# A change to a kernel

A Trainium2 kernel in raw Bass. Each change is traced through the code before it is run; then its result is given, and at the end why.

## The inputs

From the reference program:

~~~python
D_MODEL = 1024
BATCH = 1
SEQ = 256
DEPTH = 1
D_MIX = D_MODEL
D_CONV = D_MIX // 2
D_RET = D_MIX - D_CONV
N_RET_HEADS = 4
RET_HEAD_DIM = D_RET // N_RET_HEADS
CONV_WIDTH = 31
CHUNK = 128
D_FF = ((8 * D_MODEL // 3 + 255) // 256) * 256
D_PLE = 256
ROPE_BASE = 10000.0
EPS = 1e-6
D_IN = 2 * D_CONV + 4 * D_RET
GRID_W = 64
MEM_LEN = 256
HG_HEADS = 8
HG_DIM = 128
HG_WIDTH = HG_HEADS * HG_DIM
HG_CHUNK = 64
NA_HEADS = 8
NA_DIM = 64
NA_WIDTH = NA_HEADS * NA_DIM
NA_KH = 8
NA_KW = 16
CA_HEADS = 4
CA_DIM = 128
CA_WIDTH = CA_HEADS * CA_DIM
N_BRANCH = 3
D_FF_2 = 2816
CONV_W = 3
F_FLOOR = 1e-12
MASK_NEG = -1e30
IN_SIZES = (HG_WIDTH,) * 5 + (NA_WIDTH,) * 3 + (CA_WIDTH,) + (D_MODEL,) * N_BRANCH
IN_COLS = sum(IN_SIZES)
_drawn_inputs = setup_inputs
def setup_inputs(seed=0):
    out = dict(first_inputs(seed))
    for name, value in second_inputs(seed + 1).items():
        if name != "x":
            out[name + "_2"] = value
    return out
def setup_inputs(seed=0):
    import zlib
    import numpy as np
    out = dict(_drawn_inputs(seed))
    spreads = {}
    factors = {'mix_pre_norm': 4.206,
     'conv_dw_b': 4.367,
     'conv_ln_w': 7.924,
     'conv_ln_b': 8.0,
     'mix_post_norm': 7.139,
     'ffn_pre_norm': 7.204,
     'ffn_post_norm': 8.0,
     'ple_post_norm': 27.666,
     'norm_mix_2': 8.0,
     'hg_gnorm_2': 8.0,
     'na_rpb_2': 33.574,
     'mem_norm_2': 21.428,
     'norm_ffn_2': 19.438,
     'conv_b_2': 39.753,
     'norm_final_2': 21.562}
    for name, (base, spread) in spreads.items():
        noise = np.random.default_rng([zlib.crc32(name.encode()), seed]).standard_normal(out[name].shape)
        drawn = base * np.exp(spread * noise) if base else spread * noise
        out[name] = __import__('jax').numpy.asarray(drawn.astype(out[name].dtype))
    for name, factor in factors.items():
        out[name] = (out[name] * factor).astype(out[name].dtype)
    return out
~~~

## The kernel

This version passes the check below. Parts that the changes do not touch are left out, as marked.

~~~python
from contextlib import ExitStack
import numpy as np
import concourse.bass as bass
from concourse import mybir
P = 128
D = 1024
S = 256
KT = D // P
DC = 512
DFF = 2816
FT = DFF // P
CW = 31
PACKED = (1, 2, 3)
# ... lines 14 to 18 left out
NA = 8
CA = 4
RET = 4
RAW = 3
UNITS = 4
UB = 8
SBUF_WORDS = 52912
ARENA_KIB = 84
PJ = 3
ALU = mybir.AluOpType
ACT = mybir.ActivationFunctionType
F32 = mybir.dt.float32
R32 = mybir.dt.float32r
# ... lines 32 to 40 stand in the diff
    ("ff", 0, 22, 16, "dve"), ("down", 0, 1, 8 * FT, "acc"), ("down_x", 0, 4, 0, "dve"),
    ("ple", 0, 1, 64, "acc"), ("memv", 0, 2, 16, "act"), ("ple_x", 0, 4, 0, "dve"),
    ("hq", 0, 4, 16, "act"), ("hff", 0, 4, 16, "act"), ("hfb", 0, 4, 16, "act"), ("hi", 0, 4, 16, "act"),
# ... lines 44 to 66 left out
        before = [m for m in RING if m < n and b in filled_banks(m) + read_banks(m)]
# ... lines 68 to 70 left out
NBLOCKS = FIRST_BLOCK[-1]
NSLOTS = NBLOCKS // 16
# ... lines 73 to 75 left out
def fill_step(n):
    return STEP[FIRST_BLOCK[n + 1]]
# ... lines 78 to 99 left out
SQ_BEFORE = {name: sum(c for _, c in STATS[:n]) for n, (name, _) in enumerate(STATS)}
VEC_SIZES = [("dw_w", 4 * CW), ("dw_b", 4), ("ln_w", 4), ("ln_b", 4), ("lb", 16), ("gnorm", 1),
             ("dw_p", len(PACKED) * 4 * PACKS), ("conv_w", 3 * 44), ("conv_b", 44)]
VEC = {}
# ... lines 104 to 118 stand in the diff
LEVELS = [1, 2, 4, 8, 16, 32, 64]
MASKED = 5
NCONST = NPARAM + MASKED * 32
def lo_count(u, who):
    return sum(1 for e in LO_ENGINE[:u + 1] if e == who)
def ahead_target(n):
    return min(NUNITS, FIRST_BLOCK[n] // UB + UNITS)
def split_target(n):
    return min(NUNITS, (FIRST_BLOCK[n + 1] - 1) // UB + UNITS)
def behind_target(n):
# ... lines 129 to 135 stand in the diff
            return ctx.enter_context(nc.sbuf_tensor(name, [P] + shape, F32))
        def sem(name):
            return ctx.enter_context(nc.semaphore(name))
# ... lines 139 to 141 left out
        def place(name, shape, dt=F32, offset=None):
            size = int(np.prod(shape)) * 4
            if offset is None:
                offset = top[0]
                top[0] += (size + 31) // 32 * 32
            assert offset + size <= base + 4 * SBUF_WORDS, (name, offset + size - base)
            return nc.alloc_sbuf_tensor_at(name, [P] + shape, dt, offset=offset)
        w_hi = place("w_hi", [UNITS, UB, P], R32)
        w_lo = place("w_lo", [UNITS, UB, P], R32)
# ... lines 151 to 154 left out
        raw = place("raw", [RAW, 16, P])
# ... lines 156 to 158 left out
        vec = place("vec", [NVEC])
        con = place("con", [NCONST])
        rstd = place("rstd", [2 * S])
        part = place("part", [len(HALVED), 4])
        std = place("std", [S])
        sums = place("sums", [3, len(TOKEN_NORMS)])
        eps = place("eps", [1])
        spare = place("spare", [16])
        gate_tmp = place("gate_tmp", [2, 2, S])
        prod_tmp = place("prod_tmp", [2, S])
        mem_k = place("mem_k", [CA, S])
# ... lines 170 to 179 stand in the diff
        k_raw = at(13, "k_raw", RET, S)
        v_ret = at(17, "v_ret", 2, DC)
        g_ret = at(21, "g_ret", RET, S)
# ... lines 183 to 187 left out
        rope = at(49, "rope", 2, S)
# ... lines 189 to 191 left out
        mem = at(25, "mem", 2, D)
# ... lines 193 to 197 left out
        gain = {name: at(kib, "gain_" + name, D)
# ... lines 199 to 226 left out
        y_tok = y[:].rearrange("p a s -> p (a s)").rearrange("p (t d) -> p t d", t=2)
        q_tok = sq[:].rearrange("p a s -> p (a s)").rearrange("p (t d) -> p t d", t=2)
        squares = gate_tmp[:].rearrange("p a b s -> p (a b s)")
        ring = ctx.enter_context(nc.psum_tensor("ring", [P, PJ + 1, 2, S], F32))
        pj = [ring[:, i] for i in range(PJ)]
        st = ring[:, PJ].rearrange("p a s -> p (a s)")
        acc = ctx.enter_context(nc.psum_tensor("acc", [P, 2, D], F32))
        acc4 = acc[:].rearrange("p t (b a s) -> p (t b) a s", b=2, a=2)
        sc = [acc[:, i // 2, 512 * (i % 2):512 * (i % 2) + 512] for i in range(4)]
        mix_keys = sem("mix_keys")
        load_x = [sem(f"load_x{i}") for i in range(2)]
        load_ident = sem("load_ident")
        load_params = sem("load_params")
        load_mem = sem("load_mem")
        load_gain = {name: sem("load_gain_" + name) for name in GAINS}
        load_side = sem("load_side")
        slot_ready = [sem(f"slot_ready{i}") for i in range(RAW)]
        hi_ready = sem("hi_ready")
        lo_ready = {"dve": sem("lo_ready_dve"), "pool": sem("lo_ready_pool")}
        pe_step = sem("pe_step")
# ... lines 247 to 259 left out
        dev_ready = sem("dev_ready")
        e_ready = sem("e_ready")
        t_full = sem("t_full")
        t_turned = sem("t_turned")
        t_hi = sem("t_hi")
# ... lines 265 to 270 left out
        freed = {"act": sem("freed_act"), "dve": sem("freed_dve")}
        gate_done = sem("gate_done")
# ... lines 273 to 277 left out
        x_ready = sem("x_ready")
        x_half = sem("x_half")
        acc_half = sem("acc_half")
# ... lines 281 to 287 stand in the diff
        conv_loaded = sem("conv_loaded")
        w_conv_ready = sem("w_conv_ready")
        packed_conv = sem("packed_conv")
# ... lines 291 to 338 left out
        def mat(name, i=0):
            c = CONST[name] + i * P
            return con[:, c:c + P]
        def fi(name, j=0):
            return INDEX[(name, j)]
        def bank(name, j):
            b = read_banks(fi(name, j))[0]
            return acc4[:, b - PJ - 1] if b > PJ else ring[:, b]
# ... lines 347 to 367 left out
        def gate_slot(name, j):
            return (freed_count(fi(name, j), "dve") - 1) % 2
        def wait_gate_slot(eng, name, j):
            d = freed_count(fi(name, j), "dve") - 1
            if d >= 2:
                eng.wait_ge(freed["dve"], d - 1)
        def wait_read(eng, name, j):
            n = fi(name, j)
            eng.wait_ge(freed[FILLS[n][3]], freed_count(n, FILLS[n][3]))
# ... lines 377 to 396 left out
        def as_f32(v):
            return v.bitcast(F32)
        def partners(first, b):
            n = first.shape[-1] * (first.shape[1] if len(first.shape) == 3 else 1)
            return bass.AP(tensor=first.tensor, offset=first.offset,
                           ap=[first.ap[0], [2 * b, n // (2 * b)], [HG * S + b, 2], [1, b]])
        block = ctx.enter_context(nc.Block())
        @block.sync
        def _(sp):
# ... lines 406 to 417 stand in the diff
                        if c:
                            sp.wait_ge(lo_ready[who], c)
                if n == FIRST_BLOCK[fi("mhg", 1)] // 16:
                    sp.wait_ge(toep_row, 16)
                    sp.wait_ge(level_ready, 1 + len(LEVELS))
                    for half in range(2):
                        for hd in range(NA):
                            off = (hd * 15 + 5 - half) * P
                            src = bass.AP(tensor=toep.tensor, offset=toep.offset + off, ap=[[1, 64], [P, 6], [1, 64]])
# ... lines 427 to 436 stand in the diff
                    sp.dma_start(rope[:], rope_tab).then_inc(load_side, 16)
                    sp.dma_start(decay[:], decay_tab).then_inc(load_side, 16)
# ... lines 439 to 445 stand in the diff
                if n == 9:
                    sp.wait_ge(conv_stored, 16)
                    for a in range(TAPS):
                        rows = bass.AP(tensor=uconv.tensor, offset=uconv.offset + a,
                                       ap=[[CW + 1 + S, 32], [32 * (CW + 1 + S), len(PACKED) * 4], [1, UW]])
                        sp.dma_start(u4[32 * a:32 * a + 32], rows).then_inc(conv_loaded, 16)
                if n == FIRST_BLOCK[fi("wout")] // 16 + 2:
                    sp.wait_ge(sc_done, SC_RO + RET)
                    sp.dma_start(p_in[:], pt).then_inc(load_ple, 16)
                    sp.dma_start(w_ple[:], wproj).then_inc(load_ple, 16)
                if n == FIRST_BLOCK[fi("wout")] // 16 + 3:
                    sp.wait_ge(packed_conv, len(PACKED))
# ... lines 458 to 470 left out
            for p in range(4):
                tt, half = divmod(p, 2)
# ... lines 473 to 477 left out
        def _(pool):
            chain = [0]
            def link(ins):
                chain[0] += 1
                ins.then_inc(pool_chain, 1)
                return chain[0]
            nc.gpsimd.memset(conv_in[:, :, 0:CW - 1], 0.0).then_inc(pad_ready, 1)
            nc.gpsimd.memset(conv_in[:, :, CW - 1 + S:], 0.0).then_inc(pad_ready, 1)
            nc.gpsimd.memset(prod_tmp[:, 0, 0:P], 0.0).then_inc(zero_ready, 1)
            pool.wait_ge(zero_ready, 1)
            pool.dma_start(toep, prod_tmp[0:NA * 15, 0, 0:P]).then_inc(toep_zero, 16)
            pool.wait_ge(toep_zero, 16)
            pool.dma_start(toep[:, 48:79], rpb).then_inc(toep_row, 16)
            fed = [0]
            def feed(target):
                for u in range(fed[0], target):
                    if LO_ENGINE[u] == "pool":
                        pool.wait_ge(hi_ready, u + 1)
# ... lines 496 to 501 stand in the diff
            pool.wait_ge(lb_exp, 1)
            for i in range(len(PACKED)):
                c = VEC["dw_p"] + i * 4 * PACKS
                taps = vec[:, c:c + 4 * PACKS].unsqueeze(2).to_broadcast([P, 4 * PACKS, 32])
# ... lines 506 to 509 left out
            for half in range(2):
                feed(ahead_target(fi("mhg", 1 + 2 * half)))
                pool.wait_ge(lo_ready["pool"], lo_count(fed[0] - 1, "pool"))
# ... lines 513 to 520 left out
                pool.wait_ge(toep_sel, half + 1)
            feed(NUNITS)
        @block.scalar
        def _(act):
            A = nc.scalar.activation
            chain = [0]
# ... lines 527 to 533 stand in the diff
                    nc.scalar.copy(w_hi[:, u % UNITS], unit_of_raw(u)).then_inc(hi_ready, 1)
                fed[0] = max(fed[0], target)
            def mean_square(name, tt, src, spare_out):
                n = NORM[name, tt]
                A(spare_out, src, ACT.Square, scale=1.0 / 32.0, accum_out=sums[:, 0, n:n + 1]).then_inc(mean_ready, 1)
            def deviation(name, tt):
                n = NORM[name, tt]
                act.wait_ge(mean_ready, n + 1)
                A(sums[:, 1, n:n + 1], sums[:, 0, n:n + 1], ACT.Sqrt, bias=eps[:, 0:1]).then_inc(dev_ready, 1)
            def sum_squares(stage, name, tt):
                wait_sum(act, stage, tt)
# ... lines 545 to 565 left out
            def turned_hi(stage, k):
                act.wait_ge(t_turned, 4 * TURNS.index(stage) + k + 1)
                nc.scalar.copy(turned_h(stage, k, 0), turned_bank(stage, k)).then_inc(t_hi, 1)
# ... lines 569 to 585 left out
            def wait_fill(name, j, behind=True):
                n = fi(name, j)
                side = n - fi("hi", 0)
                if LEVEL_AFTER.get(side, MASKED) < MASKED:
                    level_keys(LEVEL_AFTER[side])
                feed(split_target(n))
                act.wait_ge(pe_step, fill_step(n))
                if behind:
                    feed(behind_target(n))
            def copy_fill(name, j, dst, func=None, view=None):
                wait_fill(name, j)
                src = bank(name, j)[:]
                if func is None:
                    nc.scalar.copy(dst, src).then_inc(freed["act"], 1)
                else:
# ... lines 601 to 615 stand in the diff
                deviation("mem", tt)
# ... lines 617 to 643 stand in the diff
                A(conv_y[:, j], conv_y[:, j], ACT.Silu, bias=col("ln_b", j), scale=col("ln_w", j)).then_inc(mix_full, 1)
            act.wait_ge(s_ready, RET)
            for g in range(2):
# ... lines 647 to 653 stand in the diff
                A(sq[:, 4 + hd], sc[hd][:, 0:S], ACT.Square).then_inc(ret_squares, 1)
                nc.scalar.copy(o_ret[:, hd], sc[hd][:, 0:S]).then_inc(o_copied, 1)
            act.wait_ge(ret_stat, 1)
            A(rstd[:, 0:S], st[:, 0:S], ACT.Sqrt, bias=eps[:, 0:1]).then_inc(ret_root, 1)
            copy_fill("memk", 0, mem_k[:, 0:2])
            for g in range(2):
                act.wait_ge(ret_full, 2 * g + 2)
                nc.scalar.copy(mix[:, 0, 4 + 2 * g:6 + 2 * g], o_ret[:, 2 * g:2 * g + 2]).then_inc(mix_hi, 1)
            copy_fill("memk", 1, mem_k[:, 2:4])
            prime(ACT.Sqrt)
            def proj_out(k):
                act.wait_ge(proj_done, k + 1)
                nc.scalar.copy(ple_p[:, k // 2, 512 * (k % 2):512 * (k % 2) + 512], flat(bank("proj", k))
                               ).then_inc(freed["act"], 1)
# ... lines 668 to 748 left out
            def spread_far(i):
# ... lines 750 to 753 left out
                for n, bank_ in enumerate(banks):
                    for lo in range(0, P, b):
                        shift = b if lo % (2 * b) == 0 else -b
                        ins = nc.scalar.copy(near(lo, b, shift)[:, heads * n:heads * n + heads],
# ... lines 758 to 851 left out
            for j in range(24):
                if j < 22:
# ... lines 854 to 857 left out
                    for i in range(2):
                        ins = A(gate_tmp[:, j % 2, i], bank("up", j)[:, i], ACT.Identity,
# ... lines 860 to 874 left out
        def _(dve):
            V = nc.vector
            chain = [0]
            def link(ins):
                chain[0] += 1
                ins.then_inc(dve_chain, 1)
                return chain[0]
            def after(n):
                dve.wait_ge(dve_chain, n)
            def over(v, n):
                return v.unsqueeze(1).to_broadcast([P, n, S])
# ... lines 886 to 889 left out
            fed = [0]
            def feed(target):
                for u in range(fed[0], target):
                    if LO_ENGINE[u] == "dve":
                        dve.wait_ge(hi_ready, u + 1)
                        V.tensor_tensor(w_lo[:, u % UNITS], unit_of_raw(u), as_f32(w_hi[:, u % UNITS]),
                                        ALU.subtract).then_inc(lo_ready["dve"], 1)
                fed[0] = max(fed[0], target)
# ... lines 898 to 912 left out
            def sum_scaled(name, tt):
                dve.wait_ge(mean_ready, NORM[name, tt] + 1)
# ... lines 915 to 920 left out
            def x_normed(stage, name, tt, signal):
                dve.wait_ge(x_ready, 2 * SUMS.index(stage) + tt + 1)
                normed(x, name, tt, signal)
            def normed(src, name, tt, signal):
# ... lines 925 to 932 stand in the diff
                if half:
                    wait_sum(dve, stage, 1)
# ... lines 935 to 937 left out
                scale = 0.5 if stage == "wout2" else 1.0
                V.scalar_tensor_tensor(out=x[:, 1, c], in0=acc[:, 1, c], scalar=scale, in1=x[:, 1, c], op0=ALU.mult,
                                       op1=ALU.add).then_inc(x_ready if half else x_half, 1)
# ... lines 941 to 944 left out
            def turned_lo(stage, k):
                dve.wait_ge(t_hi, 4 * TURNS.index(stage) + k + 1)
                V.tensor_tensor(turned_h(stage, k, 1), turned_bank(stage, k), as_f32(turned_h(stage, k, 0)),
                                ALU.subtract).then_inc(freed["dve"], 1)
            def wait_gate(count):
                dve.wait_ge(gate_done, count)
# ... lines 951 to 964 stand in the diff
            seen, tap_of = [0] * 4, [CW if t in PACKED else 0 for t in range(4)]
            def tap(j):
                w = tap_of[j]
                tap_of[j] = w + 1
                src = conv_in[:, j, w:w + S]
# ... lines 970 to 974 left out
                ins = V.scalar_tensor_tensor(out=conv_y[:, j], in0=src, scalar=weight, in1=conv_y[:, j],
                                             op0=ALU.mult, op1=ALU.add)
                if min(tap_of) == CW:
                    ins.then_inc(conv_ready, 1)
                else:
                    seen[j] = link(ins)
            tiles_in = [0]
            def taps(count):
                for _ in range(count):
# ... lines 984 to 1002 stand in the diff
                wait_read(dve, "qk", 2 * i + 1)
                if i:
                    dve.wait_ge(rope_ready, 1)
                V.tensor_tensor(rope_a[:], t[:], over(rope[:, 0], 4), ALU.mult)
                for a, b in ((0, 64), (64, 0)):
                    sin = rope[b:b + 64, 1].unsqueeze(1).to_broadcast([64, 4, S])
                    n = link(V.tensor_tensor(rope_b[a:a + 64], t[b:b + 64], sin, ALU.mult))
                after(n)
                V.tensor_tensor(t[:], rope_a[:], rope_b[:], ALU.add).then_inc(rope_ready, 1)
            for j in range(4):
# ... lines 1013 to 1018 stand in the diff
            after(link(V.reciprocal(lb[:, 2], lb[:, 1])))
            after(link(V.tensor_tensor(lb[:, 3], lb[:, 1], lb[:, 2], ALU.mult)))
            after(link(V.tensor_tensor(lb[:, 4], lb[:, 3], lb[:, 3], ALU.subtract)))
            after(link(V.tensor_scalar(lb[:, 4], lb[:, 4], 0.0, 1.0, ALU.max, ALU.min)))
# ... lines 1023 to 1028 left out
            V.tensor_copy(rstd[:, S:2 * S], st[:, 0:S]).then_inc(stat_read, 1)
            dve.wait_ge(stat_read, STAT["ln_mean"] + 1)
            V.tensor_tensor(conv_y[:], conv_y[:], over(rstd[:, S:2 * S], 4), ALU.subtract).then_inc(conv_ready, 1)
# ... lines 1032 to 1037 stand in the diff
                dve.wait_ge(sc_done, SC_RET + hd + 1)
                V.tensor_tensor(s_ret[:, hd], sc[hd][:, 0:384], decay[:, hd], ALU.mult).then_inc(s_ready, 1)
            def ret_gate(g):
# ... lines 1041 to 1048 left out
                dve.wait_ge(mix_hi, p + 1)
                full = conv_y[:, 2 * p:2 * p + 2] if p < 2 else o_ret[:, 2 * p - 4:2 * p - 2]
                lo_part(mix, full, 2 * p, 2 * p + 2).then_inc(mix_ready, 1)
# ... lines 1052 to 1059 stand in the diff
            feed_behind("memk", 0)
            dve.wait_ge(ret_spread, 1)
            for hd in range(RET):
# ... lines 1063 to 1067 left out
            wait_gain("mix_post")
            wait_gain("ffn_pre")
# ... lines 1070 to 1126 left out
                return link(V.tensor_tensor(y_tok[:, tt], q_tok[:, tt], gain["ple_post"][:], ALU.mult))
# ... lines 1128 to 1312 left out
            half_eps("wout2")
# ... lines 1314 to 1319 left out
            for j in range(24):
                if j < 22:
# ... lines 1322 to 1330 left out
                    for i in range(2):
# ... lines 1332 to 1335 left out
                        ins = V.scalar_tensor_tensor(out=t[:, 0:S - 1], in0=b[:, i, 1:S], scalar=col("conv_w", 88 + ct),
# ... lines 1337 to 1357 left out
            scaled = link(V.tensor_tensor(y_tok[:, 1, near], x[:, 1, near], gain["final"][:, near], ALU.mult))
# ... lines 1359 to 1362 left out
            V.scalar_tensor_tensor(out=y_tok[:, 1, far], in0=x[:, 1, far], scalar=r, in1=gain["final"][:, far],
                                   op0=ALU.mult, op1=ALU.mult).then_inc(out_ready, 1)
        @block.tensor
        def _(pe):
            mm = nc.tensor.matmul
# ... lines 1368 to 1381 left out
            def open_fill(name, j):
                n = fi(name, j)
                for m in earlier_fills(n):
                    if name in WIDE and FILLS[m][0] == name:
                        wait_summed(pe, *FILLS[m][:2])
                    else:
                        pe.wait_ge(freed[FILLS[m][3]], freed_count(m, FILLS[m][3]))
                assert at_block[0] == FIRST_BLOCK[n] or FILLS[n][2] == 0
                return wide(name, j) if name in WIDE else bank(name, j)
            def tile_out(dst, src, kts=KT, ready=None, turn=0):
                for n in range(kts):
                    kt = (n + turn) % kts
                    w = take()
                    if ready is not None:
                        ready(n)
# ... lines 1397 to 1417 stand in the diff
            def wide_pair(name, j, ready):
                b = open_fill(name, j)
# ... lines 1420 to 1428 left out
            def pair(name, j, src, kts=KT, ready=None, turn=0):
                b = open_fill(name, j)
                tile_out(b[:, 0], src, kts, ready if j == 0 else None, turn)
                tile_out(b[:, 1], src, kts, None, turn)
# ... lines 1433 to 1445 left out
            def wait_turned(name, k):
                pe.wait_ge(freed["dve"], freed_count(fi(name + "_x", k), "dve"))
            def h_turned(name):
                def ready(kt):
                    if kt % 4 == 0:
                        wait_turned(name, 2 + kt // 4)
                return ready
            def turn(name, k, src):
                b = flat(open_fill(name + "_x", k))
                tt, q = divmod(k, 2)
                if name in NORMED:
                    pe.wait_ge(t_full, 4 * NORMED.index(name) + k + 1)
                else:
                    pe.wait_ge(x_ready, 2 * SUMS.index(name) + tt + 1)
                for c in range(4):
                    t = (4 * q + c) * P
                    last = nc.tensor.transpose(b[:, c * P:c * P + P], src[:, tt, t:t + P], mat("ident"))
                last.then_inc(t_turned, 1)
            def stream(name, src, kts, ready, head=0, tail=4, ahead_of=None):
                first = first_unit(name)
# ... lines 1466 to 1506 left out
                    pe.wait_ge(stat_read, STAT[name])
            def warm(n, where):
# ... lines 1509 to 1525 stand in the diff
            def conv_packed(i, t):
                for m in range(PACKS):
# ... lines 1528 to 1588 left out
            def proj(k):
                b = flat(open_fill("proj", k))
                tt, half = divmod(k, 2)
# ... lines 1592 to 1617 left out
            def ple_ready(i, tt):
                if i % 4 == 0:
                    wait_turned("down", 2 * tt + i // 4)
            stream("down", ff_part, FT, ff_kt(0, "ff"), ahead_of={FT - 4 + 7: ("down", (0, 1))})
            stream("ple", h_part, KT, ple_ready, head=4, tail=2, ahead_of={3: ("down", (2, 3))})
            def turns_of(tt):
                def turns():
                    turn("ple", 2 * tt, y_tok)
                    turn("ple", 2 * tt + 1, y_tok)
# ... lines 1627 to 1633 stand in the diff
            def tile(t, hd, tt):
                return t[:, hd, tt * P:tt * P + P]
            def diagonal():
# ... lines 1637 to 1808 left out
def host_layout(inputs):
# ... lines 1810 to 1817 left out
    def row_blocks(w, turn=0):
        k = w.shape[0] // P
        return [[w[kt * P:(kt + 1) * P, m * P:(m + 1) * P] for m in range(8)] for kt in [(n + turn) % k for n in range(k)]]
    def vecs(a, tiles):
# ... lines 1822 to 1835 left out
    gate, up = blocks(g["w_ffn_gate"][0], range(FT)), blocks(g["w_ffn_up"][0], range(FT))
# ... lines 1837 to 1854 left out
    wstream = np.empty((NSLOTS, P, 16, P), f)
# ... lines 1856 to 1860 left out
    vec = np.concatenate([
# ... lines 1862 to 1866 left out
    con = [np.eye(P, dtype=f)] + [np.full((P, P), 1.0 / n, f) for n in (512, 128)]
    con.append(np.tile(np.eye(32, dtype=f), (4, 1)))
    for b_ in LEVELS[:MASKED]:
        row, colm = idx[:, None] % 32, idx[None, :32]
        con.append(((row // (2 * b_) == colm // (2 * b_)) & (row // b_ != colm // b_)).astype(f))
    con = np.concatenate(con, axis=1)
    half = P // 2
# ... lines 1874 to 1876 left out
    rope = np.stack([np.concatenate([cos, cos]), np.concatenate([sin, -sin])], axis=1)
# ... lines 1878 to 1882 left out
        decay[:, hd, 0:S] = d
        decay[:, hd, S:] = d[:, 0:P]
    def act_t(a, tiles):
# ... lines 1886 to 1894 stand in the diff
        "wproj": np.ascontiguousarray(g["w_ple_proj"][0].reshape(2, P, D).transpose(1, 0, 2)),
        "vecs": np.ascontiguousarray(vec), "consts": np.ascontiguousarray(con, dtype=f),
        "rope_tab": np.ascontiguousarray(rope, dtype=f), "decay_tab": decay.astype(f),
        "rpb": np.ascontiguousarray(g["na_rpb_2"][0].reshape(NA * 15, 31)[:, ::-1]),
    }
def kernel(**inputs):
# ... lines 1901 to 1906 left out
    toep = nc.dram_tensor("toep", (NA * 15, P), F32, kind="Internal").ap()
    uconv = nc.dram_tensor("uconv", (len(PACKED) * P, CW + 1 + S), F32, kind="Internal").ap()
    program(nc, out=out, toep=toep, uconv=uconv, **args)
# ... lines 1910 to 1912 left out
~~~

## The check

Each version is built for the chip and then run in the instruction-level simulator with its race detector on. The run must end, and the outputs must be finite and agree with the reference within bounds. A version can fail by a data race, a semaphore race, a deadlock, NaN or inf, wrong values, a read of memory that it has not written, or a refusal by the build. The simulator fills memory that was never written with NaN and refuses most reads of bytes that still belong to an earlier tile.

## Change 1, to the kernel above

~~~diff
--- before.py
+++ after.py
@@ -32,9 +32,9 @@
 I32 = mybir.dt.int32
 AX = mybir.AxisListType
 STAGES = [
-    ("first_x", 0, 4, 0, "dve"), ("conv", 0, 4, 16, "dve"), ("qk", 0, 4, 16, "act"),
+    ("conv", 0, 4, 16, "dve"), ("qk", 0, 4, 16, "act"),
     ("v", 0, 1, 16, "act"), ("mem_x", 0, 1, 0, "dve"), ("v", 1, 1, 16, "act"), ("mem_x", 1, 1, 0, "dve"),
-    ("g", 0, 1, 16, "act"), ("mem_x", 2, 1, 0, "dve"), ("g", 1, 1, 16, "act"), ("mem_x", 3, 1, 0, "dve"),
+    ("g", 0, 1, 16, "dve"), ("mem_x", 2, 1, 0, "dve"), ("g", 1, 1, 16, "dve"), ("mem_x", 3, 1, 0, "dve"),
     ("memk", 0, 2, 16, "act"), ("wout", 0, 1, 64, "acc"),
     ("proj", 0, 1, 0, "act"), ("wout_x", 0, 2, 0, "dve"), ("proj", 1, 2, 0, "act"), ("wout_x", 2, 2, 0, "dve"),
     ("proj", 3, 1, 0, "act"),
@@ -104,15 +104,15 @@
 for _n, _c in VEC_SIZES:
     VEC[_n] = sum(c for n, c in VEC_SIZES[:len(VEC)])
 NVEC = sum(c for _, c in VEC_SIZES)
-GAINS = ("mix_pre", "mem", "mix_post", "ffn_pre", "ffn_post", "ple_post", "mix2", "ffn2", "final")
+GAINS = ("mem", "mix_post", "ffn_pre", "ffn_post", "ple_post", "mix2", "ffn2", "final")
 TOKEN_NORMS = [("mix_pre", 0), ("mix_pre", 1), ("mem", 0), ("mem", 1),
                ("mix_post", 0), ("ffn_pre", 0), ("mix_post", 1), ("ffn_pre", 1), ("ffn_post", 0), ("ffn_post", 1),
                ("ple_post", 0), ("ple_post", 1), ("mix2", 0), ("mix2", 1),
                ("ffn2", 0), ("ffn2", 1), ("final", 0), ("final", 1)]
 NORM = {key: n for n, key in enumerate(TOKEN_NORMS)}
 SUMS = ("wout", "down", "ple", "wout2", "down2")
-NORMED = ("first", "mem", "wout", "ple", "wout2")
-TURNS = ("first", "mem", "wout", "down", "ple", "wout2")
+NORMED = ("mem", "wout", "ple", "wout2")
+TURNS = ("mem", "wout", "down", "ple", "wout2")
 HALVED = ("wout2", "down2")
 CONST = {"ident": 0, "m512": P, "m128": 2 * P, "eye": 3 * P, "mask": 3 * P + 32}
 NPARAM = 3 * P + 32
@@ -129,7 +129,7 @@
     return min(NUNITS, FIRST_BLOCK[n + 1] // UB + UNITS)
 def freed_count(n, who):
     return sum(1 for f in FILLS[:n + 1] if f[3] == who)
-def program(nc, x_tok, mem_tok, pt, wstream, wproj, vecs, gains, consts, rope_tab, decay_tab, rpb, out, toep, uconv):
+def program(nc, x_tok, x_ch, pre, mem_tok, pt, wstream, wproj, vecs, gains, consts, rope_tab, decay_tab, rpb, out, toep, uconv):
     ctx = ExitStack()
     with ctx:
         def sb(name, shape):
@@ -170,10 +170,11 @@
         mem_v = place("mem_v", [2, DC])
         lb = place("lb", [6, 16])
         soft = place("soft", [2, 3, 2])
+        pre_col = place("pre_col", [KT])
+        r_row = place("r_row", [S])
         def at(kib, name, *shape, dt=F32):
             assert 1024 * kib + 4 * np.prod(shape) <= 1024 * ARENA_KIB, name
             return place(name, list(shape), dt, offset=arena + int(1024 * kib))
-        pre_row = at(41, "pre_row", D)
         conv_in = at(0, "conv_in", 4, CW + 1 + S)
         conv_y = at(5, "conv_y", 4, S)
         q_raw = at(9, "q_raw", RET, S)
@@ -281,7 +282,18 @@
         part_ready = sem("part_ready")
         part_eps = sem("part_eps")
         ones_ready = sem("ones_ready")
-        pre_spread = sem("pre_spread")
+        load_pre = sem("load_pre")
+        load_xt = [sem(f"load_xt{i}") for i in range(2)]
+        first_unit_ready = sem("first_unit_ready")
+        first_cast = sem("first_cast")
+        xt_hi_act = sem("xt_hi_act")
+        xt_hi_dve = sem("xt_hi_dve")
+        xt_lo = sem("xt_lo")
+        pre_inverse = sem("pre_inverse")
+        row_spread = sem("row_spread")
+        row_ready = sem("row_ready")
+        conv_gated = sem("conv_gated")
+        g_ready = sem("g_ready")
         pad_ready = sem("pad_ready")
         conv_ready = sem("conv_ready")
         conv_stored = sem("conv_stored")
@@ -406,12 +418,18 @@
             def load_row(name):
                 row = bass.AP(tensor=gains.tensor, offset=gains.offset + GAINS.index(name) * D, ap=[[0, P], [1, D]])
                 sp.dma_start(gain[name][:], row).then_inc(load_gain[name], 16)
-            row = bass.AP(tensor=gains.tensor, offset=gains.offset + GAINS.index("mix_pre") * D, ap=[[D, 1], [1, D]])
-            sp.dma_start(pre_row[0:1], row).then_inc(load_gain["mix_pre"], 16)
-            sp.dma_start(x[:, 0], x_tok[:, 0]).then_inc(load_x[0], 16)
+            sp.dma_start(y[:, 0:4], x_ch[:, 0:4]).then_inc(load_xt[0], 16)
+            sp.dma_start(pre_col[:], pre).then_inc(load_pre, 16)
+            sp.dma_start(raw[:, 0, 0:UB], wstream[0][:, 0:UB]).then_inc(first_unit_ready, 16)
+            sp.dma_start(y[:, 4:8], x_ch[:, 4:8]).then_inc(load_xt[1], 16)
+            sp.dma_start(raw[:, 0, UB:], wstream[0][:, UB:]).then_inc(slot_ready[0], 16)
+            sp.dma_start(raw[:, 1], wstream[1]).then_inc(slot_ready[1], 16)
+            for tt in range(2):
+                sp.dma_start(x[:, tt], x_tok[:, tt]).then_inc(load_x[tt], 16)
             sp.dma_start(con[:, 0:P], consts[:, 0:P]).then_inc(load_ident, 16)
-            sp.dma_start(x[:, 1], x_tok[:, 1]).then_inc(load_x[1], 16)
-            for n in range(NSLOTS):
+            sp.dma_start(vec[:], vecs).then_inc(load_params, 16)
+            sp.dma_start(con[:, P:NPARAM], consts[:, P:NPARAM]).then_inc(load_params, 16)
+            for n in range(2, NSLOTS):
                 if n >= RAW:
                     for who in ("dve", "pool"):
                         c = lo_count(2 * (n - RAW) + 1, who)
@@ -427,10 +445,7 @@
                             sp.dma_start(toep_t[64 * half:64 * half + 64, hd].rearrange("p (d c) -> p d c", c=64),
                                          src).then_inc(toep_load, 16)
                 sp.dma_start(raw[:, n % RAW], wstream[n]).then_inc(slot_ready[n % RAW], 16)
-                if n == 0:
-                    sp.dma_start(vec[:], vecs).then_inc(load_params, 16)
-                    sp.dma_start(con[:, P:NPARAM], consts[:, P:NPARAM]).then_inc(load_params, 16)
-                if n == 1:
+                if n == 2:
                     sp.dma_start(mem[:], mem_tok).then_inc(load_mem, 16)
                     load_row("mem")
                 if n == 6:
@@ -439,7 +454,7 @@
                     sp.dma_start(con[:, NPARAM:], consts[:, NPARAM:]).then_inc(load_side, 16)
                 if n == 8:
                     sp.wait_ge(pad_ready, 2)
-                    sp.wait_ge(freed["dve"], freed_count(fi("conv", 3), "dve"))
+                    sp.wait_ge(conv_gated, 4)
                     rows = bass.AP(tensor=uconv.tensor, offset=uconv.offset,
                                    ap=[[CW + 1 + S, P], [P * (CW + 1 + S), len(PACKED)], [1, CW + 1 + S]])
                     sp.dma_start(rows, conv_in[:, PACKED[0]:PACKED[0] + len(PACKED)]).then_inc(conv_stored, 16)
@@ -496,6 +511,7 @@
                         nc.gpsimd.tensor_tensor(w_lo[:, u % UNITS], unit_of_raw(u), as_f32(w_hi[:, u % UNITS]),
                                                 ALU.subtract).then_inc(lo_ready["pool"], 1)
                 fed[0] = max(fed[0], target)
+            pool.wait_ge(first_cast, 1)
             feed(1)
             pool.wait_ge(toep_row, 16)
             pool.wait_ge(load_params, 32)
@@ -527,7 +543,7 @@
             fed = [0]
             def feed(target):
                 for u in range(fed[0], target):
-                    if u % 2 == 0:
+                    if u in (1, 2) or u > 3 and u % 2 == 0:
                         act.wait_ge(slot_ready[(u // 2) % RAW], 16 * (u // 2 // RAW + 1))
                     if u >= UNITS:
                         act.wait_ge(pe_step, unit_step(u - UNITS))
@@ -601,15 +617,18 @@
                     A(dst, src, func).then_inc(freed["act"], 1)
             act.wait_ge(eps_ready, 2)
             prime(ACT.Sqrt)
+            act.wait_ge(load_pre, 16)
+            act.wait_ge(load_xt[0], 16)
+            for k in range(4):
+                A(h[:, 0, k], y[:, k], ACT.Identity, scale=pre_col[:, k:k + 1]).then_inc(xt_hi_act, 1)
+            act.wait_ge(first_unit_ready, 16)
+            nc.scalar.copy(w_hi[:, 0, 0:4], raw[:, 0, 0:4]).then_inc(hi_ready, 1)
+            fed[0] = 1
+            feed(ahead_target(0))
             for tt in range(2):
                 act.wait_ge(load_x[tt], 16)
                 mean_square("mix_pre", tt, x[:, tt], q_tok[:, tt])
                 deviation("mix_pre", tt)
-            turned_hi("first", 0)
-            feed(1)
-            for k in range(1, 4):
-                turned_hi("first", k)
-            feed(ahead_target(0))
             act.wait_ge(load_mem, 16)
             for tt in range(2):
                 mean_square("mem", tt, mem[:, tt], q_tok[:, tt])
@@ -617,27 +636,41 @@
             act.wait_ge(load_params, 32)
             for j in range(4):
                 wait_fill("conv", j)
-                wait_gate_slot(act, "conv", j)
-                A(gate_tmp[:, gate_slot("conv", j), 0], bank("conv", j)[:, 1], ACT.Sigmoid).then_inc(gate_done, 1)
+                wait_read(act, "conv", j)
+                gate = gate_tmp[:, gate_slot("conv", j), 1]
+                A(gate, gate, ACT.Sigmoid).then_inc(gate_done, 1)
             act.wait_ge(lb_exp, 1)
             A(lb[:, 1], lb[:, 0], ACT.Exp).then_inc(lb_exp, 1)
             for j in range(2):
                 copy_fill("qk", j, q_raw[:, 2 * j:2 * j + 2])
             for j in range(2):
                 copy_fill("qk", 2 + j, k_raw[:, 2 * j:2 * j + 2])
-            copy_fill("v", 0, v_ret[:, :, 0:256])
+            def v_out(j):
+                wait_fill("v", j)
+                act.wait_ge(pre_inverse, 2)
+                for tt in range(2):
+                    n = NORM["mix_pre", tt]
+                    ins = A(v_ret[:, tt, 256 * j:256 * j + 256], bank("v", j)[:, tt], ACT.Identity,
+                            scale=sums[:, 2, n:n + 1])
+                ins.then_inc(freed["act"], 1)
+            def g_out(j):
+                wait_fill("g", j)
+                wait_read(act, "g", j)
+                g = g_ret[:, 2 * j:2 * j + 2]
+                A(g, g, ACT.Silu).then_inc(g_ready, 1)
+            v_out(0)
             for i, t in enumerate(PACKED):
                 act.wait_ge(packed_conv, i + 1)
                 A(conv_y[:, t], sc[t][:, 0:S], ACT.Identity, bias=col("dw_b", t)).then_inc(packed_out, 1)
             prime(ACT.Sqrt)
             turned_hi("mem", 0)
-            copy_fill("v", 1, v_ret[:, :, 256:512])
+            v_out(1)
             turned_hi("mem", 1)
             act.wait_ge(conv_ready, 2)
             A(sq[:, 0:4], conv_y[:], ACT.Square).then_inc(sq_ready, 1)
             feed(split_target(fi("g", 0)))
             root("ln_var")
-            copy_fill("g", 0, g_ret[:, 0:2], ACT.Silu)
+            g_out(0)
             turned_hi("mem", 2)
             act.wait_ge(conv_ready, 3)
             for j in range(4):
@@ -647,7 +680,7 @@
                 act.wait_ge(mix_full, 2 * g + 2)
                 nc.scalar.copy(mix[:, 0, 2 * g:2 * g + 2], conv_y[:, 2 * g:2 * g + 2]).then_inc(mix_hi, 1)
             turned_hi("mem", 3)
-            copy_fill("g", 1, g_ret[:, 2:4], ACT.Silu)
+            g_out(1)
             prime(ACT.Sqrt)
             for hd in range(RET):
                 act.wait_ge(sc_done, SC_RO + hd + 1)
@@ -925,8 +958,7 @@
                 r = inverse(name, tt)
                 for half in range(2):
                     c = slice(512 * half, 512 * half + 512)
-                    g = acc[:, 0, c] if name == "mix_pre" else gain[name][:, c]
-                    V.scalar_tensor_tensor(out=y_tok[:, tt, c], in0=src[:, tt, c], scalar=r, in1=g,
+                    V.scalar_tensor_tensor(out=y_tok[:, tt, c], in0=src[:, tt, c], scalar=r, in1=gain[name][:, c],
                                            op0=ALU.mult, op1=ALU.mult).then_inc(signal, 1)
             def half_summed(stage, half):
                 h = HALVED.index(stage)
@@ -951,14 +983,27 @@
             gates = [0]
             V.memset(spare[:, 0:1], 1.0).then_inc(eps_ready, 1)
             V.memset(eps[:], EPS).then_inc(eps_ready, 1)
-            V.memset(rstd[0:1, 0:P], 1.0).then_inc(ones_ready, 1)
-            dve.wait_ge(pre_spread, 1)
+            V.memset(rstd[:, 0:P], 1.0).then_inc(ones_ready, 1)
+            def first_lo(k):
+                V.scalar_tensor_tensor(out=h[:, 1, k], in0=y[:, k], scalar=pre_col[:, k:k + 1],
+                                       in1=as_f32(h[:, 0, k]), op0=ALU.mult, op1=ALU.subtract).then_inc(xt_lo, 1)
+            dve.wait_ge(load_pre, 16)
+            for k in range(4):
+                dve.wait_ge(xt_hi_act, k + 1)
+                first_lo(k)
+            dve.wait_ge(first_unit_ready, 16)
+            V.tensor_copy(w_hi[:, 0, 4:8], raw[:, 0, 4:8]).then_inc(first_cast, 1)
+            dve.wait_ge(load_xt[1], 16)
+            for k in range(4, 8):
+                V.tensor_scalar(h[:, 0, k], y[:, k], pre_col[:, k:k + 1], None, ALU.mult).then_inc(xt_hi_dve, 1)
+            for k in range(4, 8):
+                dve.wait_ge(xt_hi_dve, k - 3)
+                first_lo(k)
+            feed(ahead_target(0))
             for tt in range(2):
-                dve.wait_ge(load_x[tt], 16)
-                normed(x, "mix_pre", tt, t_full)
-            for k in range(4):
-                turned_lo("first", k)
-            feed(ahead_target(0))
+                n = NORM["mix_pre", tt]
+                dve.wait_ge(dev_ready, n + 1)
+                V.reciprocal(sums[:, 2, n:n + 1], sums[:, 1, n:n + 1]).then_inc(pre_inverse, 1)
             dve.wait_ge(load_params, 32)
             logits = vec[:, VEC["lb"]:VEC["lb"] + 16]
             V.tensor_tensor(lb[:, 0], logits, logits, ALU.subtract).then_inc(lb_exp, 1)
@@ -984,19 +1029,25 @@
                     left = [j for j in range(4) if tap_of[j] < CW and j < tiles_in[0]]
                     if left:
                         tap(min(left, key=lambda j: (tap_of[j], j)))
+            dve.wait_ge(row_spread, 1)
+            V.tensor_copy(r_row[:], st[:, 0:S]).then_inc(row_ready, 1)
+            dve.wait_ge(row_ready, 1)
             dve.wait_ge(pad_ready, 1)
             for j in range(4):
                 gates[0] += 1
+                dve.wait_ge(pe_step, fill_step(fi("conv", j)))
+                gated = gate_tmp[:, gate_slot("conv", j)]
+                V.tensor_tensor(gated, bank("conv", j), over(r_row[:], 2), ALU.mult).then_inc(freed["dve"], 1)
                 feed_behind("conv", j)
                 wait_gate(gates[0])
-                V.tensor_tensor(conv_in[:, j, CW - 1:CW - 1 + S], bank("conv", j)[:, 0], gate_tmp[:, gate_slot("conv", j), 0],
-                                ALU.mult).then_inc(freed["dve"], 1)
+                V.tensor_tensor(conv_in[:, j, CW - 1:CW - 1 + S], gated[:, 0], gated[:, 1],
+                                ALU.mult).then_inc(conv_gated, 1)
                 if j == 1:
                     wait_gain("mem")
                     dve.wait_ge(load_mem, 16)
                     for tt in range(2):
                         normed(mem, "mem", tt, t_full)
-                wait_read(dve, "conv", j)
+                dve.wait_ge(conv_gated, j + 1)
                 tiles_in[0] = j + 1
                 taps(4)
             def rope_of(i, t):
@@ -1013,6 +1064,7 @@
                 feed_behind("qk", j)
                 taps(4)
             dve.wait_ge(load_side, 48)
+            after(link(V.tensor_tensor(rope[:], rope[:], over(r_row[:], 2), ALU.mult)))
             rope_of(0, q_raw)
             rope_of(1, k_raw)
             dve.wait_ge(lb_exp, 2)
@@ -1032,6 +1084,11 @@
             feed_fill("g", 0)
             root("ln_var", rstd[:, 0:S])
             V.tensor_tensor(conv_y[:], conv_y[:], over(rstd[:, 0:S], 4), ALU.mult).then_inc(conv_ready, 1)
+            def g_scaled(j):
+                dve.wait_ge(pe_step, fill_step(fi("g", j)))
+                V.tensor_tensor(g_ret[:, 2 * j:2 * j + 2], bank("g", j), over(r_row[:], 2), ALU.mult
+                                ).then_inc(freed["dve"], 1)
+            g_scaled(0)
             feed_behind("g", 0)
             turned_lo("mem", 2)
             for hd in range(RET):
@@ -1052,8 +1109,9 @@
             mix_lo(0)
             mix_lo(1)
             turned_lo("mem", 3)
+            g_scaled(1)
             feed_behind("g", 1)
-            wait_read(dve, "g", 1)
+            dve.wait_ge(g_ready, 2)
             gated = [ret_gate(g) for g in range(2)]
             dve.wait_ge(ret_root, 1)
             V.reciprocal(rstd[:, 0:S], rstd[:, 0:S]).then_inc(ret_inverse, 1)
@@ -1397,21 +1455,21 @@
                     for i, (a, b) in enumerate(PASSES):
                         last = mm(dst, w[a], src[:, b, kt], start=n == 0 and i == 0, stop=n == kts - 1 and i == 2)
                     step(last, at_block[0])
-            def first_pair(name, j, stage):
+            def first_pair(name, j, passes, wait_hi, wait_lo):
                 b = open_fill(name, j)
                 for i in range(2):
                     u = at_block[0] // UB
                     at_block[0] += UB
-                    for n, (w, part_of) in enumerate(((w_hi, 0), (w_lo, 0), (w_hi, 1))):
+                    for n, (w, part_of) in enumerate(passes):
                         if n == 0:
                             pe.wait_ge(hi_ready, u + 1)
-                        if n == 1:
+                        if w is w_lo:
                             pe.wait_ge(lo_ready[LO_ENGINE[u]], lo_count(u, LO_ENGINE[u]))
                         for kt in range(KT):
-                            if i == 0 and n == 0 and kt % 4 == 0:
-                                pe.wait_ge(t_hi, 4 * TURNS.index(stage) + 3 + kt // 4)
-                            if i == 0 and n == 2 and kt % 4 == 0:
-                                wait_turned(stage, 2 + kt // 4)
+                            if i == 0 and n == 0:
+                                wait_hi(kt)
+                            if i == 0 and part_of:
+                                wait_lo(kt)
                             last = mm(b[:, i], w[:, u % UNITS, kt], h[:, part_of, kt], start=n == 0 and kt == 0,
                                       stop=n == 2 and kt == KT - 1)
                     step(last, at_block[0])
@@ -1509,17 +1567,26 @@
                 for _ in range(4 * n):
                     mm(where, mat("ident"), mat("ident"), start=True, stop=True)
             pe.wait_ge(ones_ready, 1)
-            pe.wait_ge(load_gain["mix_pre"], 16)
-            for half in range(2):
-                last = mm(sc[half][:], rstd[0:1, 0:P], pre_row[0:1, 512 * half:512 * half + 512], start=True, stop=True)
-            last.then_inc(pre_spread, 1)
+            for _ in range(16):
+                mm(sc[2][:, 0:P], rstd[:, 0:P], rstd[:, 0:P], start=True, stop=True)
+            def first_hi(kt):
+                if kt < 4:
+                    pe.wait_ge(xt_hi_act, kt + 1)
+                else:
+                    pe.wait_ge(xt_hi_dve, kt - 3)
+                if kt == 4:
+                    pe.wait_ge(first_cast, 1)
+            first_pair("conv", 0, ((w_hi, 0), (w_hi, 1), (w_lo, 0)), first_hi, lambda kt: pe.wait_ge(xt_lo, kt + 1))
+            pair("conv", 1, h)
             pe.wait_ge(load_ident, 16)
-            warm(1, sc[2][:, 0:P])
-            for k in range(4):
-                turn("first", k, y_tok)
-            first_pair("conv", 0, "first")
             pe.wait_ge(load_params, 32)
-            for j in range(1, 4):
+            pe.wait_ge(pre_inverse, 2)
+            for tt in range(2):
+                n = NORM["mix_pre", tt]
+                last = mm(st[:, tt * P:tt * P + P], sums[:, 2, n:n + 1].to_broadcast([P, P]), mat("ident"),
+                          start=True, stop=True)
+            last.then_inc(row_spread, 1)
+            for j in range(2, 4):
                 pair("conv", j, h)
             for j in range(4):
                 pair("qk", j, h)
@@ -1627,7 +1694,10 @@
                 return turns
             token_pair("memv", 0, mem_n)
             token_pair("memv", 1, mem_n, between={(1, 5): turns_of(0), (1, 7): turns_of(1)})
-            first_pair("hq", 0, "ple")
+            def ple_hi(kt):
+                if kt % 4 == 0:
+                    pe.wait_ge(t_hi, 4 * TURNS.index("ple") + 3 + kt // 4)
+            first_pair("hq", 0, ((w_hi, 0), (w_lo, 0), (w_hi, 1)), ple_hi, h_turned("ple"))
             for stage in ("hq", "hff", "hfb"):
                 for j in range(stage == "hq", 4):
                     pair(stage, j, h)
@@ -1886,9 +1956,11 @@
         return np.ascontiguousarray(a.reshape(S, tiles, P).transpose(2, 1, 0))
     return {
         "x_tok": np.ascontiguousarray(g["x"].reshape(2, P, D).transpose(1, 0, 2)),
+        "x_ch": act_t(g["x"], KT),
+        "pre": np.ascontiguousarray(g["mix_pre_norm"].reshape(KT, P).T, dtype=f),
         "mem_tok": np.ascontiguousarray(g["mem_2"].reshape(2, P, D).transpose(1, 0, 2)),
         "gains": np.ascontiguousarray(np.stack([g[n].reshape(D) for n in (
-            "mix_pre_norm", "mem_norm_2", "mix_post_norm", "ffn_pre_norm", "ffn_post_norm", "ple_post_norm", "norm_mix_2", "norm_ffn_2",
+            "mem_norm_2", "mix_post_norm", "ffn_pre_norm", "ffn_post_norm", "ple_post_norm", "norm_mix_2", "norm_ffn_2",
             "norm_final_2")]), dtype=f),
         "pt": act_t(g["p"], 2),
         "wstream": wstream,
~~~

### Trace

1. Hunks in order.
 - STAGES: `first_x` is removed, `g` 0 and 1 change owner from "act" to "dve". This moves every `freed_count`.
 - GAINS, NORMED and TURNS lose `mix_pre`/`first`.
 - `program` gains `x_ch` and `pre`; SBUF gains `pre_col` [8] and `r_row` [256] and loses `pre_row`.
 - Semaphores: `pre_spread` is replaced by twelve new ones.
 - SP: `y` is loaded from `x_ch`, raw slot 0 arrives in two halves, slot 1 early, the loop starts at 2. The `uconv` store waits `conv_gated`.
 - Pool waits `first_cast` before `feed(1)`.
 - ACT: slot waits in `feed`, `h` hi parts 0..3, half of unit 0, in-place sigmoid, `v_out`, `g_out`.
 - DVE: `normed` without the `mix_pre` case, `first_lo`, the other half of unit 0, `pre_inverse`, `r_row`, scaled conv, scaled `rope`, `g_scaled`.
 - PE: `first_pair` takes passes and waits; warm-up on `rstd`; row spread into `st`.
 - Host: `x_ch`, `pre`, one row fewer in `gains`.

2. Algebra. The old `h` held x·w·r; the new one holds x·w. Conv is multiplied by `over(r_row[:], 2)` before the sigmoid; q and k get r through `rope`, scaled once before `rope_of`; v gets the per-token scale `sums[:, 2, n:n+1]`; g gets `r_row` before Silu. `act_t` gives [P, tiles, S] and `reshape(KT, P).T` gives channel kt·128+p at [p, kt], so the two match. Values close on this algebra.

3. First weights: does any reader see half a unit? ACT writes `w_hi[:, 0, 0:4]` and raises `hi_ready` to 1; DVE writes 4:8 and raises `first_cast`. PE waits `hi_ready` 1 at n = 0 and `first_cast` at kt == 4. Pool waits `first_cast`, then `feed(1)`. The entry of `LO_ENGINE` for unit 0 is left out; the pool wait fits "pool". In ACT's `feed`, u = 1 waits `slot_ready[0]` ≥ 16, u = 2 waits `slot_ready[1]` ≥ 16, u = 3 shares that slot, u = 4 waits slot 2. `ahead_target(0)` = 4, so no `pe_step` wait is due yet. It closes for PE and for a pool-owned unit.

4. `h` parts. For kt 0..3 PE waits `xt_hi_act` kt+1, for 4..7 `xt_hi_dve` 1..4. The second pass has `part_of` 1, so `wait_lo` asks `xt_lo` 1..8, which DVE raises in k order. The third pass meets `w is w_lo` and waits `lo_ready`. For "hq" the order (hi,0), (lo,0), (hi,1) reproduces the former waits through `ple_hi` and `h_turned("ple")`.
 `y` is next overwritten by `normed(mem, ...)` on DVE, after DVE has waited `xt_hi_act` 4. Closed.

5. Row spread. Stationary operand: one column broadcast to [P, P]; moving operand: ident. The output at [m, s] is the inverse of token s in every partition, 128 columns per matmul, both in one bank. PE waits `pre_inverse` 2 and `load_ident`; DVE waits `row_spread`, copies and waits `row_ready`. The two halves have disjoint columns, and neither accumulates, so the bit clearing that the Trainium skill's PSUM page gives for `first_mm` does no harm. The warm-up matmuls read `rstd[:, 0:P]` after `ones_ready` and write `sc[2]`; PE later writes that bank with its own packed conv. Closed.

6. Gate slots in conv. `freed_count` of conv j is j+1, so slots are 0, 1, 0, 1. DVE writes the slot and raises `freed["dve"]` to j+1; ACT waits that, applies Sigmoid in place and raises `gate_done` to j+1; DVE waits it, multiplies and waits `conv_gated` j+1. At j = 2 slot 0 has been read and that read waited for. Closed.

7. Does the count in `freed["dve"]` still name the right fill now that g belongs to DVE? Fill order from STAGES with owner "dve": conv 0..3 (1..4), mem_x 0 (5), mem_x 1 (6), g 0 (7), mem_x 2 (8), g 1 (9), mem_x 3 (10). So `freed_count(g 1)` is 9 and that of mem_x 3 is 10.
 DVE's program order must raise the semaphore in the same order. For g 0: `g_scaled(0)` stands before `turned_lo("mem", 2)`, so increments 7 and 8 match, with the mem 0 and 1 calls in lines left out before it.

8. For g 1 the printed lines are `turned_lo("mem", 3)`, then `g_scaled(1)`. The ninth increment therefore comes from mem 3, and the tenth from `g_scaled(1)`: the two are swapped against the fill order.
 ACT runs `turned_hi("mem", 3)`, which feeds that `turned_lo`, then `g_out(1)`: `wait_fill("g", 1)` (a `pe_step` value) and `wait_read(act, "g", 1)`, that is `freed["dve"]` ≥ 9. That wait is met when `turned_lo("mem", 3)` completes, before `g_scaled(1)` has written anything.

9. Does anything else order them? ACT next executes `A(g, g, ACT.Silu)` on `g_ret[:, 2:4]`. Its `wait_fill` only calls `feed`, which waits weight slots and `pe_step`, neither raised by `g_scaled(1)`. DVE's `g_scaled(1)` waits only `pe_step` for g 1. The engines are independent processors, and the Trainium skill's overview page says unsynchronised access to the same memory is a hazard.
 So ACT's read and in-place write of `g_ret[:, 2:4]` run beside DVE's write of the same bytes. `dve.wait_ge(g_ready, 2)` comes after `g_scaled(1)` and does not help; it can be met while the result is overwritten by unsilued values.

10. Further effect: a later PE fill of g 1's bank waits through `open_fill` for 9 as well, an increment that does not come from `g_scaled(1)`. The exact bank comes from lines left out. Waits for mem_x 3 ask 10, which comes late rather than early. The increments all come from DVE in a fixed order, so this is not two sources meeting one wait; it is a wait attached to the wrong instruction.

11. Remaining: `t_full` and `t_turned` use the shortened NORMED and TURNS, and `mem` is first in both; `turned_hi("first", ...)`, `turn("first", ...)` and the `normed` calls went together. `gains` rows match GAINS. `inverse` is left out.

12. Ranking. The unordered pair on `g_ret[:, 2:4]` holds on every schedule, because the only wait between the engines is met by the preceding instruction. If ACT runs first it would also read bytes not yet written, and wrong values could follow; the race detector is expected to name the pair first. Forecast: a data race between `g_scaled(1)` on DVE and the Silu of `g_out(1)` on ACT.

Verdict before the run: it fails with a data race (chance of passing: 4 in 100).

### Result

The version failed with a data race.

~~~text
RaceCondition: Single-core race (core 0)
READ(g_ret_77) without proper synchronization with prior op WRITE(g_ret_77) which is DVE instruction #120, but this READ is only synchronized with DVE instructions through #119.
Prior Instruction I-2648 : DVE TensorTensor wait:S[pe_step]>=24 out=[dt.float32@g_ret_77_set+512:[[1024, 128], [1, 512]]] in=[dt.float32@ring_set+1024:[[2048, 128], [1, 512]], dt.float32@r_row_71_set:[[256, 128], [0, 2], [1, 256]]] op=AluOpType.mult  update:S[freed_dve]++1
Current Instruction I-1000 : ACT Activation wait:S[freed_dve]>=9 out=[dt.float32@g_ret_77_set+512:[[1024, 128], [1, 512]]] in=[dt.float32@g_ret_77_set+512:[[1024, 128], [1, 512]], 0, 1, 0] func=ActivationFunctionType.Silu  update:S[g_ready]++1
~~~

## Trying a fix

Step 8 found this fault. I-2648, DVE #120, is g_scaled(1)'s write of g_ret; I-1000 is g_out(1)'s Silu. Its freed_dve >= 9 covers DVE only through #119. The ninth increment must come from g_scaled(1), as STAGES orders it; g_scaled(0) already stands correctly.

~~~diff
--- before.py
+++ after.py
@@ -1109,6 +1109,6 @@
             mix_lo(0)
             mix_lo(1)
+            g_scaled(1)
             turned_lo("mem", 3)
-            g_scaled(1)
             feed_behind("g", 1)
             dve.wait_ge(g_ready, 2)
~~~

The ninth increment now follows the scaled write, and the tenth follows mem 3, so both the Silu and later bank fills wait for the right reader. A deadlock seems unlikely: g 1 precedes mem_x 3 in the fills, and feed_behind("v", 1) has already supplied both of g 1's units. PE order and bank choice rest partly on left-out lines, and the first race may have hidden another fault. Chance of passing: 88 in 100.

The patched version passed the check.

The run confirms that `g_scaled(1)` now makes the ninth increment that the Silu waits for; the patched version was not run on a chip. The patch cures the fault and keeps every part of the change. It gives up only `turned_lo("mem", 3)` running ahead of g 1's scaling. "Already stands correctly" and "has already supplied both" rest partly on left-out lines: the `turned_lo` calls for mem 0 and 1, and `feed_behind`.

## Why change 1 failed

The rule comes from the code: `freed_count` counts by STAGES order, so an owner's increments must follow that order.

In the earlier kernel g 1 was owned by "act" and `copy_fill` on ACT wrote `g_ret` itself, so its Silu waited on no count of DVE's.

A chip could be harmed too: its engines run in parallel and only semaphores order them (the Trainium skill's architecture overview).

The trace in hindsight. The forecast was right. Step 8 decided it, with the count from step 7.

Step 1 is false in "twelve new ones": the added lines create thirteen semaphores under twelve names, since `load_xt` holds two. It is false too in "This moves every `freed_count`": the "act" counts of qk and v stay at 1 to 6, since the removed `first_x` belonged to "dve" and g comes after them. Step 9's "only calls `feed`" omits that `wait_fill` also waits `pe_step` itself. Nothing rests on these.

Step 3 rested on the left-out `LO_ENGINE`, and step 7 on left-out `turned_lo` calls for mem 0 and 1; the message confirms the table's count for g 1 and fits a ninth increment by mem 3. Step 10's wait of 9 for g 1's bank counts the same misplaced increment, with the bank's next user not printed; in the patched version `g_scaled(1)` makes that increment, so that wait too is right.

The pass settles, for the simulator, the algebra, row spread and half-unit casts of steps 2 to 6.

To carry over. When a change moves a fill to another engine and waits come from a count over a table, list that engine's increments in program order beside the table's order and check that each wait number belongs to the instruction it is meant for.
